# A change to a kernel

A Trainium2 kernel in raw Bass. Each change is traced through the code before it is run; then its result is given, and at the end why.

## The inputs

From the reference program:

~~~python
D_MODEL = 1024
BATCH = 1
SEQ = 256
DEPTH = 2
HEAD_DIM = 64
ROPE_THETA = 10000.0
LN_EPS = 1e-5
A_HEADS = 8
IDX_HEADS = 8
IDX_DIM = 32
DSA_TOPK = 256
DSA_QBLOCK = 128
B_HEADS = 8
B_GROUPS = ((128, 1), (512, 4), (2048, 16))
B_QBLOCK = 128
C_HEADS = 8
MOBA_BLOCK = 256
MOBA_TOPK = 3
MOBA_QCHUNK = 32
N_EXPERTS = 64
N_GROUPS = 8
TOPK_GROUPS = 4
TOP_K = 8
EXPERT_DIM = 256
SHARED_DIM = 256
ROUTED_SCALE = 2.5
ALPHA = (2 * DEPTH) ** 0.25
BETA = (8 * DEPTH) ** -0.25
IN_WIDTHS = (A_HEADS * HEAD_DIM, HEAD_DIM, HEAD_DIM, IDX_HEADS * IDX_DIM, IDX_DIM, IDX_HEADS,
             B_HEADS * HEAD_DIM, B_HEADS * HEAD_DIM, B_HEADS * HEAD_DIM,
             C_HEADS * HEAD_DIM, C_HEADS * HEAD_DIM, C_HEADS * HEAD_DIM,
             D_MODEL, D_MODEL, D_MODEL)
IN_WIDTH = sum(IN_WIDTHS)
kernel_name = 'hybrid_dsa_dilated_moba_moe_block'
F32 = jnp.float32
_drawn_inputs = setup_inputs
def setup_inputs(seed: int = 0) -> dict:
    key = jax.random.key(seed)
    ks = jax.random.split(key, 24)
    D, L = D_MODEL, DEPTH
    nrm = lambda k, shape, s: jax.random.normal(k, shape, F32) * s
    return {
        'x': nrm(ks[0], (BATCH, SEQ, D), 1.0),
        'c': nrm(ks[1], (BATCH, D), 1.0),
        'ada_w': nrm(ks[2], (L, D, 6 * D), 0.1 * D ** -0.5),
        'ada_b': nrm(ks[3], (L, 6 * D), 0.01),
        'w_in': nrm(ks[4], (L, D, IN_WIDTH), D ** -0.5),
        'ik_norm_g': 1.0 + nrm(ks[5], (L, IDX_DIM), 0.02),
        'ik_norm_b': nrm(ks[6], (L, IDX_DIM), 0.02),
        'w_br_a': nrm(ks[7], (L, A_HEADS * HEAD_DIM, D), (A_HEADS * HEAD_DIM) ** -0.5),
        'w_br_b': nrm(ks[8], (L, B_HEADS * HEAD_DIM, D), (B_HEADS * HEAD_DIM) ** -0.5),
        'w_br_c': nrm(ks[9], (L, C_HEADS * HEAD_DIM, D), (C_HEADS * HEAD_DIM) ** -0.5),
        'w_out': nrm(ks[10], (L, D, D), BETA * D ** -0.5),
        'ln1_g': 1.0 + nrm(ks[11], (L, D), 0.02),
        'ln1_b': nrm(ks[12], (L, D), 0.02),
        'w_router': nrm(ks[13], (L, D, N_EXPERTS), D ** -0.5),
        'router_bias': nrm(ks[14], (L, N_EXPERTS), 0.01),
        'w_gate': nrm(ks[15], (L, N_EXPERTS, D, EXPERT_DIM), D ** -0.5),
        'w_up': nrm(ks[16], (L, N_EXPERTS, D, EXPERT_DIM), D ** -0.5),
        'w_down': nrm(ks[17], (L, N_EXPERTS, EXPERT_DIM, D), BETA * EXPERT_DIM ** -0.5),
        'ws_gate': nrm(ks[18], (L, D, SHARED_DIM), D ** -0.5),
        'ws_up': nrm(ks[19], (L, D, SHARED_DIM), D ** -0.5),
        'ws_down': nrm(ks[20], (L, SHARED_DIM, D), BETA * SHARED_DIM ** -0.5),
        'ln2_g': 1.0 + nrm(ks[21], (L, D), 0.02),
        'ln2_b': nrm(ks[22], (L, D), 0.02),
    }
def setup_inputs(seed=0):
    import zlib
    import numpy as np
    out = dict(_drawn_inputs(seed))
    spreads = {}
    factors = {}
    for name, (base, spread) in spreads.items():
        noise = np.random.default_rng([zlib.crc32(name.encode()), seed]).standard_normal(out[name].shape)
        drawn = base * np.exp(spread * noise) if base else spread * noise
        out[name] = __import__('jax').numpy.asarray(drawn.astype(out[name].dtype))
    for name, factor in factors.items():
        out[name] = (out[name] * factor).astype(out[name].dtype)
    return out
~~~

## The kernel

This version passes the check below. Parts that the changes do not touch are left out, as marked.

~~~python
from contextlib import ExitStack
import concourse.bass as bass
from concourse import mybir
F32 = mybir.dt.float32
F32R = mybir.dt.float32r
ALU = mybir.AluOpType
ACT = mybir.ActivationFunctionType
AX = mybir.AxisListType
P = 128
NEG = -1.0e30
SELECTED = -5.0e29
LIMIT = 64
def build(nc, x, cT, ada_w, adaT_b, ada_b, w_in, ik_gb, w_br_a, w_br_b, w_br_c, w_out, ln_gb,
          w_router, router_bias, w_gate, w_up, w_down, ws_gate, ws_up, ws_down,
          ident_c, perm_c, rope_c, ropei_tok_c, mask_c, lnT_c, before_c, slot_c, out):
    L, D, WIN = w_in.shape
    S = x.shape[0]
    E, F = w_gate.shape[1], w_gate.shape[3]
    DH, IH, ID = 64, 8, 32
    KD = D // P
    KF = F // P
    NT = S // P
    SC = 512
# ... lines 24 to 30 left out
    KALL = sum(KEYS)
    A_Q, A_SMALL, B_Q, B_K, B_V, C_Q, C_K, C_V, G_A = 0, 512, 936, 1448, 1960, 2472, 2984, 3496, 4008
    SMALL = B_Q - A_SMALL
    assert WIN == G_A + 3 * D and D == 1024 and NT == 2 and F == 256
# ... lines 35 to 37 left out
    OWN_ADA = (4, 6, 5, 7, 10, 8, 11, 9)
    EVERY = 3 * KD // len(OWN_ADA)
    ada_with = [[[(l + 1, NEXT_ADA[n])] if n in NEXT_ADA and l + 1 < L else [] for n in GROUPS] for l in range(L)]
    own_ada = [[(l, j) for j in OWN_ADA] for l in range(L)]
    ada_order = [(0, j) for j in range(4)] + [a for l in range(L) for g in ada_with[l] + [own_ada[l]] for a in g]
    items = [(0, "ada", j) for j in range(4)]
    for l in range(L):
        for n, name in enumerate(GROUPS):
# ... lines 46 to 52 stand in the diff
    N_DMAS = {"sh_gu": 2, "ln": 2, "scratch": 0}
    start, landed, before_in = {}, {}, {}
# ... lines 55 to 61 stand in the diff
            owner[u] = it
        count[pos] += 16 * N_DMAS.get(it[1], 1)
        landed[it] = count[pos]
        pos = (pos + size) % UNITS
    WIN_AT = {"qa": A_Q, "small": A_SMALL, "qb": B_Q, "kb": B_K, "vb": B_V, "qc": C_Q, "kc": C_K, "vc": C_V}
    NROPE, NTOK, NIDX, NGB = 23, 6, NT * IH, 3 * KD
    CAP = 64
    NP = E // 2
    with ExitStack() as ctx:
        def sb(name, shape, dt=F32):
            return ctx.enter_context(nc.sbuf_tensor(name, shape, dt))
        def sem(name):
            return ctx.enter_context(nc.semaphore(name))
        pb = ctx.enter_context(nc.psum_tensor("pb", [P, 8, 512], F32))
        ring = sb("ring", [P, UNITS * UNIT])
        experts = sb("experts", [P, 2, 2, 3, KD * F])
        xs = sb("xs", [P, NT, D])
        with ExitStack() as shared:
# ... lines 80 to 82 left out
            acc = fp32("acc", [P, 2, SC])
            yacc = fp32("yacc", [P, NT, D])
            hbuf = fp32("hbuf", [P, 4 * S])
            eh = fp32("eh", [P, KF * S])
# ... lines 87 to 92 left out
        ident = sb("ident", [P, P])
        perm = sb("perm", [P, 2, P])
        rope = sb("rope", [P, 4, S])
        ropei_tok = sb("ropei_tok", [P, 2, NT, ID // 2])
        masks = sb("masks", [P, 3, KALL])
# ... lines 98 to 101 left out
        adaT_bias = sb("adaT_bias", [P, L, 4, KD])
        ikgb = sb("ikgb", [P, L, 2, ID])
        rbias = sb("rbias", [P, L, E])
        lnT = sb("lnT", [P, L, 2, 2, KD])
        turnT = sb("turnT", [P, 2, KD])
        silu_c = sb("silu_c", [P, 3, KD])
# ... lines 108 to 116 left out
        before = sb("before", [P, P])
# ... lines 118 to 122 left out
        at = [0]
        def part(*shape):
# ... lines 125 to 127 left out
            a = lend[:, at[0]:at[0] + n]
            at[0] += n
            assert at[0] <= 2 * 3 * KD * F
# ... lines 131 to 135 left out
        qT = [part(4, S) for _ in range(3)]
# ... lines 137 to 140 left out
        oT = [part(4, S) for _ in range(3)]
# ... lines 142 to 149 left out
        raw = eh[:].rearrange("p (a n) -> p a n", a=2)
# ... lines 151 to 153 left out
        ki_tmp = sb("ki_tmp", [P, NT, ID])
        ki_prod = sb("ki_prod", [P, 4, NT, ID // 2])
        ki_done = sb("ki_done", [P, 1])
        wi = sb("wi", [P, NT, IH])
        mv = sb("mv", [P, NT, 2])
        ve = small[:, 2:4]
# ... lines 160 to 173 stand in the diff
        gu_landed = [sem(f"gu_landed{i}") for i in range(2)]
        wd_landed = [sem(f"wd_landed{i}") for i in range(2)]
        gu_free = sem("gu_free")
        wd_free = sem("wd_free")
        gbias_landed = sem("gbias_landed")
        ada_landed = [sem(f"ada_landed{i}") for i in range(3)]
        silu_exp = sem("silu_exp")
        silu_den = sem("silu_den")
        ones_ready = sem("ones_ready")
        acc_ready = sem("acc_ready")
# ... lines 184 to 212 left out
        eg_ready = sem("eg_ready")
        merged_done = sem("merged_done")
        y_done = sem("y_done")
        var_ready = sem("var_ready")
        rstd_ready = sem("rstd_ready")
        norm_done = sem("norm_done")
# ... lines 219 to 225 stand in the diff
        placed = sem("placed")
        flag_ready = sem("flag_ready")
        def per_layer(name):
            return [sem(f"{name}{l}") for l in range(L)]
        a_gu, a_exp, a_h, a_down, a_yacc, a_chain = (per_layer(n) for n in (
            "all_gu", "all_exp", "all_h", "all_down", "all_yacc", "all_chain"))
# ... lines 232 to 235 left out
        sig_ready, h_tok_ready = per_layer("sig_ready"), per_layer("h_tok_ready")
# ... lines 237 to 244 left out
            def __init__(self, eng, s):
                self.eng, self.s, self.n, self.turn = eng, s, 0, 0
            def __call__(self, ins):
                ins.then_inc(self.s, 1)
                self.n += 1
                self.eng.wait_ge(self.s, self.turn + self.n)
# ... lines 251 to 258 stand in the diff
            eng.wait_ge(ring_landed[start[(l,) + item]], landed[(l,) + item])
        def scratch(l):
            a = ring_ap(l, ("scratch", 0))
            return (a[:, 0:D].rearrange("p (k s) -> p k s", k=KD),
                    a[:, D:D + F],
                    a[:, D + F:D + 2 * F],
                    a[:, D + 2 * F:D + 3 * F].rearrange("p (k s) -> p k s", k=KF),
# ... lines 266 to 268 left out
        def _(sp):
            def used(item):
# ... lines 271 to 273 left out
                if kind == "ada":
                    sp.wait_ge(acc_ready, ada_order.index((l, j)) + 1)
                elif kind in rope_at:
                    sp.wait_ge(proj_done, NROPE * l + rope_at[kind])
                elif kind in tok_at:
                    sp.wait_ge(tok_done, NTOK * l + tok_at[kind])
# ... lines 280 to 286 stand in the diff
                    sp.wait_ge(sh_gu_done, l + 1)
                elif kind == "router":
                    sp.wait_ge(router_done, l + 1)
                elif kind == "sh_d":
                    sp.wait_ge(sh_down, l + 1)
                else:
                    sp.wait_ge(norm_done, 2 * l + 2)
            def load_item(item):
# ... lines 295 to 297 left out
                for it in sorted(before_in[item], key=items.index):
                    used(it)
                dst, s = ring_ap(l, (kind, j)), ring_landed[start[item]]
                if kind == "ada":
                    sp.dma_start(dst.rearrange("p (k c) -> p k c", k=KD),
                                 ada_w[l, :, j * SC:(j + 1) * SC].rearrange("(p k) c -> p k c", k=KD)).then_inc(s, 16)
                elif kind in WIN_AT or kind == "gate":
                    c0 = WIN_AT[kind] if kind in WIN_AT else G_A + j * SC
                    w = SMALL if kind == "small" else SC
                    sp.dma_start(dst.rearrange("p (k c) -> p k c", k=KD)[:, :, 0:w],
                                 w_in[l, :, c0:c0 + w].rearrange("(p k) c -> p k c", k=KD)).then_inc(s, 16)
                elif kind == "br":
                    w, c0 = (w_br_a, w_br_b, w_br_c)[j // 2], (j % 2) * SC
                    sp.dma_start(dst.rearrange("p (b c) -> p b c", b=4),
                                 w[l, :, c0:c0 + SC].rearrange("(b p) c -> p b c", p=P)).then_inc(s, 16)
                elif kind == "wout":
                    sp.dma_start(dst.rearrange("p (k c) -> p k c", k=KD),
                                 w_out[l, :, j * SC:(j + 1) * SC].rearrange("(k p) c -> p k c", p=P)).then_inc(s, 16)
                elif kind == "ln":
                    for m in range(2):
                        sp.dma_start(dst[:, m * D:(m + 1) * D], ln_gb[l, j, m].partition_broadcast(P)).then_inc(s, 16)
                elif kind == "sh_gu":
                    for m, w in enumerate((ws_gate, ws_up)):
                        sp.dma_start(dst[:, m * UNIT:(m + 1) * UNIT], w[l].rearrange("(p k) c -> p (k c)", k=KD)).then_inc(s, 16)
                elif kind == "sh_d":
                    sp.dma_start(dst, ws_down[l].rearrange("(p k) c -> p (k c)", k=KF)).then_inc(s, 16)
                else:
                    sp.dma_start(dst[:, 0:KD * E], w_router[l].rearrange("(p k) c -> p (k c)", k=KD)).then_inc(s, 16)
            def load_pair(l, slot, e0, used=None):
                if used is not None:
                    sp.wait_ge(gu_free, used)
                for m, w in enumerate((w_gate, w_up)):
                    sp.dma_start(experts[:, slot, :, m, :],
                                 w[l, bass.ds(e0, 2)].rearrange("e (p k) c -> p e (k c)", k=KD)).then_inc(gu_landed[slot], 16)
                if used is not None:
                    sp.wait_ge(wd_free, used)
                sp.dma_start(experts[:, slot, :, 2, :],
                             w_down[l, bass.ds(e0, 2)].rearrange("e (p k) c -> p e (k c)", k=KF)).then_inc(wd_landed[slot], 16)
            EARLY = 2
            at = 0
            for l in range(L):
# ... lines 339 to 350 stand in the diff
                        load_item(items[at])
                        at += 1
                with sp.Fori(1, NP // 2) as i:
                    for slot in range(2):
                        load_pair(l, slot, i * 4 + 2 * slot, i * 2 + (NP * l + slot - 1))
            sp.wait_ge(norm_done, 2 * L)
            sp.dma_start(out.rearrange("(t p) d -> p t d", p=P), xs[:]).then_inc(out_stored, 16)
            sp.wait_ge(out_stored, 16)
        @block.gpsimd
        def _(pool):
            nc.gpsimd.memset(powc[:], -0.5).then_inc(pool_chain, 1)
            pool.wait_ge(pool_chain, 1)
            def rstd(n, t):
                o = slice(t, t + 1) if t is not None else slice(0, NT)
                pool.wait_ge(var_ready, n)
                nc.gpsimd.tensor_tensor(rs[:, o], ve[:, o], powc[:, o], ALU.pow).then_inc(rstd_ready, 1)
# ... lines 367 to 372 stand in the diff
                rstd(5 * l + 1, None)
                for i in range(HC):
                    pool.wait_ge(den_ready, HC * l + i + 1)
                    for t in range(NT):
                        a = lg[:, i % 4, KOFF[t]:KOFF[t] + KEYS[t]]
                        ins = nc.gpsimd.tensor_scalar(a, a, rden[:, i % 4, t:t + 1], 1.0, ALU.mult, ALU.mult)
# ... lines 379 to 382 left out
        def _(pe):
            mm = nc.tensor.matmul
            def transpose_x(n):
                for t in range(NT):
                    if n:
                        pe.wait_ge(xn_ready, 2 * (n - 1) + t + 1)
                    for k in range(KD):
                        o = (k % 2) * S + t * P
                        ins = nc.tensor.transpose(pb[:, k // 2, o:o + P], xs[:, t, k::KD], ident[:])
                        if k % 2 and t == NT - 1:
                            ins.then_inc(xT_done, 1)
            def contract(dst, lhs, rhs, n):
                for k in range(n):
                    ins = mm(dst, lhs(k), rhs(k), start=(k == 0), stop=(k == n - 1))
                return ins
            def modulation(l, j):
                a = ada_order.index((l, j))
                pe.wait_ge(acc_ready, a + 1)
# ... lines 401 to 409 left out
            def rotate_half(r, l):
# ... lines 411 to 413 left out
                mm(pb[:, 2 + r % 2, 0:S], perm[:, 1 if r in (5, 6) else 0, :], raw[:, r % 2, :], start=True, stop=True)\
                    .then_inc(perm_done, 1)
            def projections(l):
                r = turned_upto = 0
                for n, (name, blocks) in enumerate(zip(GROUPS, BLOCKS)):
                    mods = list(ada_with[l][n])
                    wait_item(pe, l, (name, 0))
                    w = ring_ap(l, (name, 0)).rearrange("p (k c) -> p k c", k=KD)
# ... lines 422 to 436 left out
                    if name in ("small", "vb", "vc"):
                        g = ("small", "vb", "vc").index(name)
# ... lines 439 to 460 left out
            def indexer(l):
                pe.wait_ge(ki_ready, l + 1)
                for t in range(NT):
                    ins = nc.tensor.transpose(pb[:, 7, S + t * P:S + (t + 1) * P], ki_tok[:, t * P:(t + 1) * P], ident[:])
# ... lines 465 to 487 left out
            def turn_probs(l, i):
# ... lines 489 to 491 left out
                for m in range(3):
                    ins = nc.tensor.transpose(pb[:, 2 + i % 2, m * P:(m + 1) * P], lg[:, i % 4, m * P:(m + 1) * P], ident[:])
# ... lines 494 to 515 left out
            def branches(l):
                pe.wait_ge(o_read, HC // 2 * (l + 1))
                for j in range(NGB):
                    br, k, n = j // KD, j % KD, j // 4
                    if j % 4 == 0:
                        wait_item(pe, l, ("gate", n))
                        wait_item(pe, l, ("br", n))
                        wg = ring_ap(l, ("gate", n)).rearrange("p (k c) -> p k c", k=KD)
                        wb = ring_ap(l, ("br", n)).rearrange("p (b c) -> p b c", b=4)
                    if j >= 2:
                        pe.wait_ge(merged_done, NGB * l + j - 1)
                    c = slice((k % 4) * P, (k % 4 + 1) * P)
                    contract(pb[:, 2 + j % 2, 0:S], lambda b: wb[:, b, c], lambda b: oT[br][:, b, :], 4)
                    contract(pb[:, j % 2, 0:S], lambda q: wg[:, q, c], lambda q: uT[:, q, :], KD).then_inc(gb_done, 1)
                    if j >= EVERY + 1 and (j - EVERY - 1) % EVERY == 0:
                        modulation(*own_ada[l][(j - EVERY - 1) // EVERY])
                modulation(*own_ada[l][-1])
# ... lines 533 to 543 stand in the diff
                wait_item(pe, l, ("router", 0))
                w = ring_ap(l, ("router", 0))[:, 0:KD * E].rearrange("p (k c) -> p k c", k=KD)
                pe.wait_ge(uT_lo, 2 * l + 2)
                pe.wait_ge(uT_hi, 2 * l + 2)
                for t in range(NT):
                    ins = contract(pb[:, 2, t * E:(t + 1) * E], lambda k: uT[:, k, t * P:(t + 1) * P], lambda k: w[:, k, :], KD)
                ins.then_inc(router_done, 1)
# ... lines 551 to 569 left out
            def shared_down(l):
                pe.wait_ge(sh_h, l + 1)
                wait_item(pe, l, ("sh_d", 0))
                down(ring_ap(l, ("sh_d", 0)).rearrange("p (k c) -> p k c", k=KF), sh_down)
# ... lines 574 to 588 left out
            def compact(l):
                for t in (1, 0):
                    if t == 0:
                        pe.wait_ge(sh_h, l + 1)
                    for k in range(KD):
                        o = (k % 4) * P
                        ins = nc.tensor.transpose(pb[:, 2 * t + k // 4, o:o + P], uT[:, k, t * P:(t + 1) * P], ident[:])
                    ins.then_inc(utok_done[l], 1)
                pe.wait_ge(utok_ready[l], NT)
                xg, _, h_tok, hgT, weigh = scratch(l)
# ... lines 599 to 607 left out
                def up(n, slot, landed):
                    pe.wait_ge(xg0_ready[l], n)
                    pe.wait_ge(gu_landed[slot], landed)
                    for k in range(KD):
                        if k == 4:
                            pe.wait_ge(xg1_ready[l], n)
                        for e in range(2):
                            ins = mm(pb[64 * e:64 * e + 64, 2, :], xg[:, k, CAP * e:CAP * (e + 1)],
                                     experts[:, slot, e, 0:2, k * F:(k + 1) * F], start=(k == 0), stop=(k == KD - 1))
                    ins.then_inc(gu_free, 1)
                def turn(n, read):
# ... lines 619 to 622 left out
                    for k in range(KF):
                        nc.tensor.transpose(pb[:, 3, k * P:(k + 1) * P], h_tok[:, k::KF], ident[:])
                    for t in range(NT):
                        ins = nc.tensor.transpose(pb[:, 3, S + t * P:S + (t + 1) * P], weigh[:, t, :], ident[:])
# ... lines 627 to 662 left out
                shared_down(l)
                step(0, 0, first=True)
                with pe.Fori(0, (NP - 4) // 2) as i:
                    step(i, 1)
                    step(i, 2)
                for p in range(NP - 3, NP):
# ... lines 669 to 682 stand in the diff
                mix_out(l)
                transpose_x(2 * l + 1)
                router(l)
                wait_item(pe, l, ("sh_gu", 0))
                w = ring_ap(l, ("sh_gu", 0)).rearrange("p (q k c) -> p q k c", q=2, k=KD)
                gate_or_up(0, w[:, 0])
# ... lines 689 to 692 left out
                with pe.If(crowded > 0):
                    all_tokens(l)
                with pe.Else():
                    compact(l)
        @block.scalar
        def _(act):
# ... lines 699 to 709 stand in the diff
                    act.wait_ge(xT_done, KD // 2 * n + k // 2 + 1)
                    ins = nc.scalar.activation(uT[:, k, :], pb[:, k // 2, (k % 2) * S:(k % 2 + 1) * S], ACT.Identity,
                                               scale=turnT[:, 0, k:k + 1], bias=turnT[:, 1, k:k + 1])
                ins.then_inc(uT_hi, 1)
            def rotary(l, r):
                act.wait_ge(proj_done, NROPE * l + r + 1)
# ... lines 716 to 726 left out
            def indexer(l):
# ... lines 728 to 730 left out
                for t in range(NT):
                    for h in range(IH):
# ... lines 733 to 735 left out
                        nc.scalar.activation(relu[:, i % 2, 0:KEYS[t]], pb[:, 4 + i % 2, 0:KEYS[t]], ACT.Relu,
                                             scale=float(ID) ** -0.5).then_inc(relu_ready, 1)
                        i += 1
            def soft(l, i):
                act.wait_ge(max_ready, HC * l + i + 1)
                for t in range(NT):
                    a = lg[:, i % 4, KOFF[t]:KOFF[t] + KEYS[t]]
                    ins = nc.scalar.activation(a, a, ACT.Exp, bias=negmax[:, i % 4, t:t + 1],
                                               accum_out=esum[:, i % 4, t:t + 1])
                ins.then_inc(exp_done, 1)
            def probs_out(l, i):
                act.wait_ge(pt_done, HC * l + i + 1)
# ... lines 748 to 762 stand in the diff
                cp(oT[br][:, hp % 4, :], pb[:, 4 + hp % 2, 0:S]).then_inc(o_read, 1)
            def all_tokens(l):
                with act.Fori(0, E // 4) as i:
                    for e in range(4):
# ... lines 767 to 773 stand in the diff
            def compact(l):
                xg, sig, _, hgT, _ = scratch(l)
                for t in (1, 0):
                    act.wait_ge(utok_done[l], NT - t)
                    cp(u_half[:, t, 0].rearrange("p k c -> p (k c)"), pb[:, 2 * t:2 * t + 2, :].rearrange("p b n -> p (b n)"))\
                        .then_inc(utok_hi[l], 1)
                def gathered(n):
                    act.wait_ge(xg_done[l], n * 2 - 1)
                    cp(xg[:, 0:4, :].rearrange("p k s -> p (k s)"), pb[:, 0, :]).then_inc(xg0_ready[l], 1)
# ... lines 783 to 789 stand in the diff
                    cp(hgT.rearrange("p k s -> p (k s)"), pb[:, 3, 0:F]).then_inc(hgT_ready[l], 1)
                    for half in range(2):
                        act.wait_ge(*((wd_free, i * 2 + (NP * l + q + 1)) if half else (y0_done[l], n)))
                        if not half:
                            act.wait_ge(unchoose_ready[l], n)
                        nc.scalar.mul(y_half[:, 0, half * 512:(half + 1) * 512], pb[:, half, :], gate_of[:, 0:1])\
# ... lines 796 to 803 left out
            for l in range(L):
                modulate_hi(2 * l)
                r = 0
                for blocks, tok in zip(BLOCKS, (None, 0, None, None, 1, None, None, 2)):
                    for _ in range(blocks):
                        rotary(l, r)
                        r += 1
                    if tok is not None:
                        token_rows(l, tok)
# ... lines 813 to 819 stand in the diff
                    if 2 <= i < HC + 2:
                        probs_out(l, i - 2)
                    if i >= 4 and i % 2 == 0:
                        heads_out(l, (i - 4) // 2)
                for j in range(NGB):
                    act.wait_ge(gb_done, NGB * l + j + 1)
# ... lines 826 to 839 stand in the diff
                    all_tokens(l)
                with act.Else():
                    compact(l)
        @block.vector
        def _(dve):
            v = nc.vector
            link = Chain(dve, dve_chain)
            v.memset(ones[:], 1.0).then_inc(ones_ready, 1)
            dve.wait_ge(silu_exp, 1)
            link(v.tensor_scalar(silu_c[:, 1, :], silu_c[:, 1, :], 1.0, None, ALU.add))
            link(v.reciprocal(silu_c[:, 2, :], silu_c[:, 1, :]))
            link(v.tensor_tensor(silu_c[:, 1, :], silu_c[:, 0, :], silu_c[:, 2, :], ALU.mult))
            evacuated = []
            def mod_evacuate(l, j):
                dve.wait_ge(mod_done, ada_order.index((l, j)) + 1)
                evacuated.append((l, j))
                piece, half = j // 2, j % 2
                if piece in (2, 5):
# ... lines 858 to 860 left out
                    a = g_bc[:, q, half * SC:(half + 1) * SC]
                    v.scalar_tensor_tensor(a, pb[:, 6, :], 1.0, a, ALU.add, ALU.add).then_inc(mod_read, 1)
                else:
                    q = (0, 1, None, 2, 3)[piece]
                    h = slice(64 * half, 64 * half + 64)
                    v.scalar_tensor_tensor(modT[h, l, q, :], pb[h, 7, q * KD:(q + 1) * KD], float(q % 2),
                                           adaT_bias[h, l, q, :], ALU.add, ALU.add).then_inc(mod_read, 1)
# ... lines 868 to 874 stand in the diff
                if chunks[0] == 0:
                    if n >= 2 and ada_order[n - 2] not in evacuated:
                        mod_evacuate(*ada_order[n - 2])
                    if (l, j) in own_ada[l]:
                        dve.wait_ge(landed_sem, value)
                    else:
                        wait_item(dve, l, ("ada", j))
                for k in chunks:
                    if k == 0:
                        ins = v.tensor_scalar(a, w[:, 0, :], silu_c[:, 1, 0:1], None, ALU.mult)
                    else:
                        ins = v.scalar_tensor_tensor(a, w[:, k, :], silu_c[:, 1, k:k + 1], a, ALU.mult, ALU.add)
                    if k < KD - 1:
                        link(ins)
                if chunks[-1] == KD - 1:
                    if n >= 2:
                        dve.wait_ge(mod_read, n - 1)
                    ins.then_inc(acc_ready, 1)
# ... lines 893 to 900 left out
            def prepare_turn(n):
# ... lines 902 to 907 left out
                else:
                    g = lnT[:, (n - 1) // 2, (n - 1) % 2]
# ... lines 910 to 916 left out
            def rotary(l, r):
# ... lines 918 to 921 left out
                v.tensor_tensor(ropetmp[:, 0, :], raw[:, r % 2, :], rope[:, q, :], ALU.mult)
                dve.wait_ge(perm_done, NROPE * l + r + 1)
                link(v.tensor_tensor(ropetmp[:, 1, :], pb[:, 2 + r % 2, 0:S], rope[:, q + 1, :], ALU.mult))
                v.tensor_tensor(ROPE_DST[r], ropetmp[:, 0, :], ropetmp[:, 1, :], ALU.add).then_inc(rope_done, 1)
            def indexer_keys(l):
# ... lines 927 to 948 left out
                v.tensor_tensor(ki_prod[:, 0], x1, ropei_tok[:, 0], ALU.mult)
                v.tensor_tensor(ki_prod[:, 1], x2, ropei_tok[:, 1], ALU.mult)
                v.tensor_tensor(ki_prod[:, 2], x2, ropei_tok[:, 0], ALU.mult)
                link(v.tensor_tensor(ki_prod[:, 3], x1, ropei_tok[:, 1], ALU.mult))
                dst = ki_tok[:, 0:NT * P].rearrange("p (t c i) -> p t c i", t=NT, c=4)
                for c in range(4):
                    v.tensor_tensor(dst[:, :, c, 0:H], ki_prod[:, 0], ki_prod[:, 1], ALU.subtract)
                    ins = v.tensor_tensor(dst[:, :, c, H:ID], ki_prod[:, 2], ki_prod[:, 3], ALU.add)
# ... lines 957 to 959 left out
            def indexer(l):
                i = 0
                for t in range(NT):
                    o = slice(KOFF[t], KOFF[t] + KEYS[t])
                    for h in range(IH):
                        dve.wait_ge(relu_ready, NIDX * l + i + 1)
                        other = masks[:, CAUSAL, o] if h == 0 else score[:, o]
# ... lines 967 to 979 left out
            def indexed_mask():
                link(v.tensor_scalar(masks[:, INDEXED, :], score, SELECTED, NEG, ALU.is_ge, ALU.mult))
                link(v.tensor_tensor(masks[:, INDEXED, :], masks[:, INDEXED, :], masks[:, CAUSAL, :], ALU.add))
            MASK_OF = (DILATED, CAUSAL, INDEXED)
            def logits(l, i):
# ... lines 985 to 987 left out
                link(v.scalar_tensor_tensor(lg[:, i % 4, :], pb[:, i % 2, 0:KALL], SCALE, masks[:, MASK_OF[i // 8], :],
# ... lines 989 to 996 left out
            def sigmoid_den(a, link=link):
                link(v.tensor_scalar(a, a, 1.0, None, ALU.add))
                link(v.reciprocal(a, a))
            def merge(l):
                for j in range(NGB):
# ... lines 1002 to 1009 left out
                    part = j % EVERY * 3
                    modulation_part(*own_ada[l][j // EVERY], range(part, min(part + 3, KD)))
                for a in own_ada[l][-2:]:
                    mod_evacuate(*a)
                dve.wait_ge(mod_read, ada_order.index(own_ada[l][-1]) + 1)
                dve.wait_ge(merged_done, NGB * (l + 1))
            PARTS = [(t, half) for half in range(2) for t in range(NT)]
            def norm(n, weighted=False):
                for t in range(NT):
                    for half in range(2):
# ... lines 1020 to 1022 left out
                        else:
                            dve.wait_ge(y_done, 4 * (n // 2) + 2 * t + half + 1)
                            gy = acc[:, half, :]
                            link(v.tensor_tensor(gy, pb[:, 4 + 2 * half + t, :], g_bc[:, n % 2, o], ALU.mult))
                        link(v.scalar_tensor_tensor(xs[:, t, o], xs[:, t, o], ALPHA, gy, ALU.mult, ALU.add))
                        link(v.bn_stats(stats[:, 2 * t + half, :], xs[:, t, o]))
# ... lines 1029 to 1031 left out
                    v.tensor_scalar(xs[:, t, :], xs[:, t, :], mv[:, t, 0:1], rs[:, t:t + 1], ALU.subtract, ALU.mult)\
                        .then_inc(xn_ready, 1)
                dve.wait_ge(xn_ready, 2 * n + 2)
            def affine(n):
                wait_item(dve, n // 2, ("ln", n % 2))
                if n < 2 * L - 1:
                    dve.wait_ge(xT_done, KD // 2 * (n + 2))
                ln_bc = ring_ap(n // 2, ("ln", n % 2)).rearrange("p (m d) -> p m d", m=2)
                for m, op in enumerate((ALU.mult, ALU.add)):
                    for t in range(NT):
                        ins = v.tensor_tensor(xs[:, t, :], xs[:, t, :], ln_bc[:, m, :], op)
# ... lines 1043 to 1046 left out
            def route(l):
                dve.wait_ge(er_ready, l + 1)
                sc, biased, gm, w = rt[:, 0], rt[:, 1], rt[:, 2], rt[:, 3]
                sigmoid_den(sc)
# ... lines 1051 to 1080 left out
                v.tensor_scalar(sel, w, 1.5 * NEG, None, ALU.is_lt).then_inc(chosen, 1)
                dve.wait_ge(chosen, l + 1)
                link(v.tensor_tensor(w, sel, sc, ALU.mult))
                link(v.tensor_reduce(gsum[:, 0, :], w, AX.X, ALU.add))
                link(v.reciprocal(gsum[:, 1, :], gsum[:, 0, :]))
                for t in range(NT):
                    ins = v.tensor_scalar(gates[:, t, :], w[:, t, :], gsum[:, 1, t:t + 1], 2.5, ALU.mult, ALU.mult)
# ... lines 1088 to 1094 stand in the diff
                sel = rt[:, 4]
                dve.wait_ge(placed, l + 1)
                link(v.scalar_tensor_tensor(place[:], pb[:, 3, 0:2 * E].rearrange("p (t e) -> p t e", t=NT), 1.0, sel,
                                            ALU.add, ALU.mult))
                v.tensor_scalar(place[:], place[:], -1.0, None, ALU.add)
                link(v.tensor_reduce(gsum[:, 0, 0:1], pb[:, 3, 2 * E:3 * E], AX.X, ALU.max))
                v.tensor_scalar(flag[:], gsum[:, 0, 0:1], float(LIMIT), None, ALU.is_gt).then_inc(flag_ready, 1)
                dve.wait_ge(flag_ready, l + 1)
            def column(a, t, e):
                return a[:].rearrange("p t e -> p (t e)")[:, bass.ds(e + t * E, 1)]
            def all_tokens(l):
                link = Chain(dve, a_chain[l])
                dve.wait_ge(sh_down, l + 1)
# ... lines 1108 to 1114 stand in the diff
                        dve.wait_ge(a_exp[l], i * 4 + (e + 1))
                        ffn_h(link, a_h[l])
                        dve.wait_ge(a_down[l], i * 4 + (e + 1))
                        dve.wait_ge(a_yacc[l], i * 4 + (e + 1))
                        for t, half in PARTS:
                            a = yacc[:, t, half * 512:(half + 1) * 512]
                            ins = v.scalar_tensor_tensor(a, pb[:, 4 + 2 * half + t, :], column(gates, t, i * 4 + e), a,
                                                         ALU.mult, ALU.add)
                        ins.then_inc(a_yacc[l], 1)
                    assert link.n == 4 * K
# ... lines 1125 to 1129 left out
            def compact(l):
                link = Chain(dve, c_chain[l])
                xg, sig, h_tok, _, weigh = scratch(l)
# ... lines 1133 to 1149 left out
                        for e in range(2):
                            ins = v.tensor_scalar(weigh[:, t, CAP * e:CAP * (e + 1)], slots[:], column(place, t, e0 + e),
                                                  column(gates, t, e0 + e), ALU.is_equal, ALU.mult)
                    ins.then_inc(weigh_ready[l], 1)
                def gathered(n):
                    dve.wait_ge(xg_done[l], n * 2)
                    v.tensor_copy(xg[:, 4:8, :].rearrange("p k s -> p (k s)"), pb[:, 1, :]).then_inc(xg1_ready[l], 1)
# ... lines 1157 to 1163 stand in the diff
                        gathered(n + 1)
                    if turn < NP - 2:
                        choice(e0 + 4, None)
                    dve.wait_ge(hgT_ready[l], n)
                    v.tensor_reduce(gate_of[:], pb[:, 3, F:2 * F], AX.X, ALU.add)
                    v.tensor_scalar(unchoose[:, q % 2, :], pb[:, 3, F:2 * F], 0.0, None, ALU.is_gt).then_inc(unchoose_ready[l], 1)
# ... lines 1170 to 1195 left out
            for l in range(L):
# ... lines 1197 to 1207 left out
                for n, blocks in enumerate(BLOCKS):
# ... lines 1209 to 1228 left out
                merge(l)
                prepare_turn(2 * l + 1)
                norm(2 * l)
                modulate(2 * l + 1)
                affine(2 * l)
                if l < L - 1:
# ... lines 1235 to 1241 stand in the diff
                with dve.If(crowded > 0):
                    all_tokens(l)
                with dve.Else():
                    compact(l)
                dve.wait_ge(yg_ready, l + 1)
                norm(2 * l + 1, weighted=True)
            affine(2 * L - 1)
def constants(S):
    import numpy as np
    P, NEG = 128, np.float32(-1.0e30)
    NT = S // P
# ... lines 1253 to 1256 left out
    rope = np.zeros((P, 4, S), np.float32)
    perm = np.zeros((P, 2, P), np.float32)
    for n, dim in enumerate((64, 32)):
        c, s = rope_tables(dim)
        h = dim // 2
        for p in range(P):
            rope[p, 2 * n], rope[p, 2 * n + 1] = c[:, p % h], s[:, p % h]
            if p % dim < h:
                perm[p + h, n, p] = -1.0
            else:
                perm[p - h, n, p] = 1.0
    c, s = rope_tables(32)
    ropei = np.stack([c.reshape(NT, P, 16), s.reshape(NT, P, 16)]).transpose(2, 0, 1, 3)
    masks = np.full((P, 2, P + S), NEG, np.float32)
    for t, off in ((0, 0), (1, P)):
# ... lines 1272 to 1274 left out
        masks[:, 0, off:off + P * (t + 1)] = np.where(d >= 0, np.float32(0), NEG)
# ... lines 1276 to 1278 left out
        masks[:, 1, off:off + P * (t + 1)] = np.where(count > 0, np.log(np.maximum(count, 1)), NEG)
    return {"ident": np.eye(P, dtype=np.float32), "perm": perm, "rope": rope,
            "ropei_tok": np.ascontiguousarray(ropei), "masks": masks,
            "before": np.triu(np.ones((P, P), np.float32), 1),
            "slots": np.tile(np.arange(64, dtype=np.float32), (P, 1))}
def kernel(**inputs):
# ... lines 1285 to 1288 left out
    g = {n: _np.asarray(a) for n, a in inputs.items()}
    L, D, KD = g["w_in"].shape[0], g["w_in"].shape[1], 8
# ... lines 1291 to 1293 left out
    arrays = {
        "x": g["x"][0], "cT": g["c"].reshape(128, KD), "ada_w": g["ada_w"],
        "adaT_b": _np.ascontiguousarray(ada_b[:, (0, 1, 3, 4)].transpose(2, 0, 1, 3)), "ada_b": g["ada_b"],
        "w_in": g["w_in"], "ik_gb": _np.stack([g["ik_norm_g"], g["ik_norm_b"]], 1),
        "w_br_a": g["w_br_a"], "w_br_b": g["w_br_b"], "w_br_c": g["w_br_c"], "w_out": g["w_out"],
# ... lines 1299 to 1302 left out
        "ident_c": c["ident"], "perm_c": c["perm"], "rope_c": c["rope"], "ropei_tok_c": c["ropei_tok"], "mask_c": c["masks"],
        "lnT_c": _np.ascontiguousarray(ln_gb.reshape(L, 2, 2, 128, KD).transpose(3, 0, 1, 2, 4)),
# ... lines 1305 to 1308 left out
    for name, a in arrays.items():
# ... lines 1310 to 1316 left out
~~~

## The check

Each version is built for the chip and then run in the instruction-level simulator with its race detector on. The run must end, and the outputs must be finite and agree with the reference within bounds. A version can fail by a data race, a semaphore race, a deadlock, NaN or inf, wrong values, a read of memory that it has not written, or a refusal by the build. The simulator fills memory that was never written with NaN and refuses most reads of bytes that still belong to an earlier tile. The race detector takes semaphore waits and drains, with what follows from them, as order. Queue order serves between TensorE's matmuls and transposes, except in the row-tile case below; on another engine it does not order a compute instruction's write after an earlier compute instruction's read, whatever the distance. It also counts as data races, when nothing orders them, two engines on one PSUM bank and 32-partition quadrant, reads included; two matmuls from different row tiles of one tiling mode into one bank and quadrant; and two Pool instructions in which different Q7 cores both read or both write the same 16 partitions, the cores being counted from each operand's start partition. A wait on an engine's compute instruction covers its earlier compute instructions. Most reads of SBUF or PSUM bytes last written under another tensor's name are refused, padding included.

## Change 1, to the kernel above

~~~diff
--- before.py
+++ after.py
@@ -46,7 +46,7 @@
             items += [(m, "ada", j) for m, j in ada_with[l][n]] + [(l, name, 0)]
         for n in range(6):
             items += [(l, "gate", n), (l, "br", n)]
-        items += [(l, "wout", 0), (l, "wout", 1), (l, "ln", 0), (l, "router", 0), (l, "sh_gu", 0), (l, "sh_d", 0),
+        items += [(l, "wout", 0), (l, "ln", 0), (l, "router", 0), (l, "sh_gu", 0), (l, "sh_d", 0),
                   (l, "ln", 1), (l, "scratch", 0)]
     UNITS, UNIT = 6, KD * F
     ONE_UNIT = ("br", "ln", "router", "sh_d", "scratch")
@@ -55,7 +55,7 @@
     owner, count, pos = [None] * UNITS, [0] * UNITS, 0
     for it in items:
         size = 1 if it[1] in ONE_UNIT else 2
-        pos = {("wout", 0): 0, ("ln", 1): 4}.get(it[1:], pos if pos + size <= UNITS else 0)
+        pos = {("gate", 0): 0, ("ln", 1): 4}.get(it[1:], pos if pos + size <= UNITS else 0)
         start[it] = pos
         before_in[it] = {owner[u] for u in range(pos, pos + size)} - {None}
         for u in range(pos, pos + size):
@@ -160,14 +160,15 @@
         rs = small[:, 4:6]
         gscore = sb("gscore", [P, 3, NT, 8])
         gsum = sb("gsum", [P, 2, NT])
+        FIRST_LOADS = [(ident[:], ident_c), (adaT_bias[:], adaT_b), (xs[:], x.rearrange("(t p) d -> p t d", p=P))]
         CONST_LOADS = [
-            (xs[:], x.rearrange("(t p) d -> p t d", p=P)), (ident[:], ident_c), (perm[:], perm_c), (lnT[:], lnT_c),
-            (rope[:], rope_c), (ropei_tok[:], ropei_tok_c), (masks[:, 0:2, :], mask_c), (adaT_bias[:], adaT_b),
+            (perm[:], perm_c), (lnT[:], lnT_c),
+            (rope[:], rope_c), (ropei_tok[:], ropei_tok_c), (masks[:, 0:2, :], mask_c),
             (before[:], before_c), (slots[:], slot_c),
             (ikgb[:].rearrange("p l a i -> p (l a i)"), ik_gb.rearrange("l a i -> (l a i)").partition_broadcast(P)),
             (rbias[:].rearrange("p l e -> p (l e)"), router_bias.rearrange("l e -> (l e)").partition_broadcast(P)),
         ]
-        N_CONSTS = len(CONST_LOADS)
+        first_landed = sem("first_landed")
         consts_landed = sem("consts_landed")
         c_landed = sem("c_landed")
         ring_landed = [sem(f"ring_landed{u}") for u in range(UNITS)]
@@ -219,7 +220,7 @@
         router_done = sem("router_done")
         er_ready = sem("er_ready")
         sh_gu_done = sem("sh_gu_done")
-        sh_exp = sem("sh_exp")
+        sh_sig = sem("sh_sig")
         sh_h = sem("sh_h")
         sh_down = sem("sh_down")
         chosen = sem("chosen")
@@ -251,8 +252,8 @@
         def ring_ap(l, item):
             o = start[(l,) + item] * UNIT
             return ring[:, o:o + UNIT * (1 if item[0] in ONE_UNIT else 2)]
-        def ada_buffer(l, m):
-            n = len(OWN_ADA) * l + m
+        def lent_buffer(l, m):
+            n = (len(OWN_ADA) + 1) * l + m
             a = experts[:, 0].rearrange("p e m n -> p (e m n)")[:, (n % 3) * KD * SC:(n % 3 + 1) * KD * SC]
             return a.rearrange("p (k c) -> p k c", k=KD), ada_landed[n % 3], 16 * (n // 3 + 1)
         def wait_item(eng, l, item):
@@ -280,7 +281,7 @@
                 elif kind in ("gate", "br"):
                     sp.wait_ge(gb_done, NGB * l + 4 * (j + 1))
                 elif kind == "wout":
-                    sp.wait_ge(y_done, 4 * l + 3 + j)
+                    sp.wait_ge(y_done, 4 * l + 3)
                 elif kind == "ln":
                     sp.wait_ge(norm_done, 2 * l + j + 1)
                 elif kind == "sh_gu":
@@ -339,12 +340,10 @@
                 end = items.index((l, "scratch", 0))
                 while at < end:
                     load_item(items[at])
-                    if items[at] == (l, "router", 0):
-                        sp.wait_ge(acc_ready, ada_order.index(own_ada[l][-1]) + 1)
-                        load_pair(l, 0, 0)
                     at += 1
                 at += 1
                 sp.wait_ge(y_done, 4 * (l + 1))
+                load_pair(l, 0, 0)
                 load_pair(l, 1, 2)
                 if l < L - 1:
                     for _ in range(EARLY):
@@ -367,6 +366,8 @@
             for l in range(L):
                 if l:
                     pool.wait_ge(norm_done, 2 * l)
+                else:
+                    pool.wait_ge(acc_ready, 4)
                 for m, piece in enumerate((2, 5)):
                     pool.dma_start(g_bc[:, m, :], ada_b[l, piece * D:(piece + 1) * D].partition_broadcast(P))\
                         .then_inc(gbias_landed, 16)
@@ -533,11 +534,13 @@
             def mix_out(l):
                 pe.wait_ge(merged_done, NGB * (l + 1))
                 pe.wait_ge(mod_read, ada_order.index(own_ada[l][-1]) + 1)
-                for half in range(2):
-                    wait_item(pe, l, ("wout", half))
-                for t in range(NT):
-                    for half in range(2):
-                        w = ring_ap(l, ("wout", half)).rearrange("p (k c) -> p k c", k=KD)
+                wait_item(pe, l, ("wout", 0))
+                left = ring_ap(l, ("wout", 0)).rearrange("p (k c) -> p k c", k=KD)
+                right, landed_sem, value = lent_buffer(l, len(OWN_ADA))
+                for t in range(NT):
+                    for half, w in enumerate((left, right)):
+                        if half and t == 0:
+                            pe.wait_ge(landed_sem, value)
                         contract(pb[:, 4 + 2 * half + t, :], lambda k: mergedT[:, k, t * P:(t + 1) * P],
                                  lambda k: w[:, k, :], KD).then_inc(y_done, 1)
             def router(l):
@@ -669,14 +672,16 @@
                     step(p // 2, p % 2, last=(p == NP - 1))
                 scatter(NP, (NP - 1) % 2, last=True)
             for l in range(L):
-                pe.wait_ge(consts_landed, 16 * N_CONSTS)
-                pe.wait_ge(ones_ready, 1)
                 if l == 0:
+                    pe.wait_ge(first_landed, 16 * len(FIRST_LOADS))
+                    pe.wait_ge(ones_ready, 1)
                     for j in range(4):
                         modulation(0, j)
                 transpose_x(2 * l)
                 pe.wait_ge(uT_lo, 2 * l + 1)
                 pe.wait_ge(uT_hi, 2 * l + 1)
+                if l == 0:
+                    pe.wait_ge(consts_landed, 16 * len(CONST_LOADS))
                 projections(l)
                 attention(l)
                 branches(l)
@@ -699,11 +704,13 @@
             def cp(dst, src):
                 return nc.scalar.copy(dst, src)
             act.dma_start(silu_c[:, 0, :], cT).then_inc(c_landed, 16)
+            for dst, src in FIRST_LOADS:
+                act.dma_start(dst, src).then_inc(first_landed, 16)
+            act.wait_ge(c_landed, 16)
+            nc.scalar.activation(silu_c[:, 1, :], silu_c[:, 0, :], ACT.Exp, scale=-1.0).then_inc(silu_exp, 1)
+            act.wait_ge(acc_ready, 3)
             for dst, src in CONST_LOADS:
                 act.dma_start(dst, src).then_inc(consts_landed, 16)
-            act.wait_ge(c_landed, 16)
-            nc.scalar.activation(silu_c[:, 1, :], silu_c[:, 0, :], ACT.Exp, scale=-1.0).then_inc(silu_exp, 1)
-            act.wait_ge(consts_landed, 16 * N_CONSTS)
             def modulate_hi(n):
                 act.wait_ge(turnT_ready, n + 1)
                 for k in range(KD // 2, KD):
@@ -748,15 +755,18 @@
                 if i >= 2:
                     act.wait_ge(pv_done, HC * l + i - 1)
                 cp(pT[:, i % 2, :], pb[:, 2 + i % 2, 0:KALL]).then_inc(pt_ready, 1)
-            def load_ada(l, m):
+            def lend_load(l, m):
                 if m >= 3:
                     act.wait_ge(acc_ready, ada_order.index(own_ada[l][m - 3]) + 1)
                 elif l:
                     act.wait_ge(gu_free, NP * l)
                     act.wait_ge(wd_free, NP * l)
-                a, s, _ = ada_buffer(l, m)
-                j = OWN_ADA[m]
-                act.dma_start(a, ada_w[l, :, j * SC:(j + 1) * SC].rearrange("(p k) c -> p k c", k=KD)).then_inc(s, 16)
+                a, s, _ = lent_buffer(l, m)
+                if m < len(OWN_ADA):
+                    src = ada_w[l, :, OWN_ADA[m] * SC:(OWN_ADA[m] + 1) * SC].rearrange("(p k) c -> p k c", k=KD)
+                else:
+                    src = w_out[l, :, SC:2 * SC].rearrange("(k p) c -> p k c", p=P)
+                act.dma_start(a, src).then_inc(s, 16)
             def heads_out(l, hp):
                 act.wait_ge(pv_done, HC * l + 2 * hp + 2)
                 br = (1, 2, 0)[hp // 4]
@@ -767,7 +777,7 @@
                         act.wait_ge(a_gu[l], i * 4 + (e + 1))
                         if e % 2:
                             act.sem_inc(gu_free, 1)
-                        nc.scalar.activation(eh[:], pb[:, 0, :], ACT.Exp, scale=-1.0).then_inc(a_exp[l], 1)
+                        nc.scalar.activation(eh[:], pb[:, 0, :], ACT.Sigmoid).then_inc(a_exp[l], 1)
                         if e % 2:
                             act.wait_ge(a_down[l], i * 4 + (e + 1))
                             act.sem_inc(wd_free, 1)
@@ -783,7 +793,7 @@
                 def step(i, q, last=False):
                     n = i * 2 + (q + 1)
                     act.wait_ge(gu_free, i * 2 + (NP * l + q + 1))
-                    nc.scalar.activation(sig, pb[:, 2, 0:F], ACT.Exp, scale=-1.0).then_inc(sig_ready[l], 1)
+                    nc.scalar.activation(sig, pb[:, 2, 0:F], ACT.Sigmoid).then_inc(sig_ready[l], 1)
                     if not last:
                         gathered(n + 1)
                     act.wait_ge(turned[l], n)
@@ -813,7 +823,7 @@
                     if r == 11 and tok is None:
                         indexer(l)
                 for m in range(3):
-                    load_ada(l, m)
+                    lend_load(l, m)
                 for i in range(HC + 3):
                     if i < HC:
                         soft(l, i)
@@ -826,14 +836,14 @@
                     if j >= 2:
                         act.wait_ge(merged_done, NGB * l + j - 1)
                     nc.scalar.activation(sg[:, j % 2, :], pb[:, j % 2, 0:S], ACT.Sigmoid).then_inc(eg_ready, 1)
-                    if j % EVERY == 0 and 3 <= j // EVERY + 2 < len(OWN_ADA):
-                        load_ada(l, j // EVERY + 2)
+                    if j % EVERY == 0 and 3 <= j // EVERY + 2 <= len(OWN_ADA):
+                        lend_load(l, j // EVERY + 2)
                 modulate_hi(2 * l + 1)
                 act.wait_ge(router_done, l + 1)
                 nc.scalar.activation(rt[:, 0, :, :], pb[:, 2, 0:NT * E].rearrange("p (t e) -> p t e", t=NT), ACT.Exp,
                                      scale=-1.0).then_inc(er_ready, 1)
                 act.wait_ge(sh_gu_done, l + 1)
-                nc.scalar.activation(eh[:], pb[:, 0, :], ACT.Exp, scale=-1.0).then_inc(sh_exp, 1)
+                nc.scalar.activation(eh[:], pb[:, 0, :], ACT.Sigmoid).then_inc(sh_sig, 1)
                 act.wait_ge(flag_ready, l + 1)
                 crowded = act.value_load(flag[0:1, 0:1], min_val=0, max_val=1)
                 with act.If(crowded > 0):
@@ -868,7 +878,7 @@
             def modulation_part(l, j, chunks):
                 n = ada_order.index((l, j))
                 if (l, j) in own_ada[l]:
-                    w, landed_sem, value = ada_buffer(l, OWN_ADA.index(j))
+                    w, landed_sem, value = lent_buffer(l, OWN_ADA.index(j))
                 else:
                     w = ring_ap(l, ("ada", j)).rearrange("p (k c) -> p k c", k=KD)
                 a = acc[:, n % 2, :]
@@ -1088,7 +1098,6 @@
                 link(ins)
             def ffn_h(link, done):
                 a = eh[:]
-                sigmoid_den(a, link)
                 link(v.tensor_tensor(a, a, pb[:, 0, :], ALU.mult))
                 v.tensor_tensor(hT.rearrange("p k n -> p (k n)"), a, pb[:, 1, :], ALU.mult).then_inc(done, 1)
             def crowding(l):
@@ -1108,7 +1117,7 @@
                 for t, half in PARTS:
                     ins = v.tensor_copy(yacc[:, t, half * 512:(half + 1) * 512], pb[:, 4 + 2 * half + t, :])
                 ins.then_inc(a_yacc[l], 1)
-                K = 3
+                K = 1
                 with dve.Fori(0, E // 4) as i:
                     for e in range(4):
                         link.turn = i * (4 * K)
@@ -1157,7 +1166,6 @@
                 def step(i, q, turn=0):
                     n, e0 = i * 2 + (q + 1), i * 4 + 2 * q
                     dve.wait_ge(sig_ready[l], n)
-                    sigmoid_den(sig, link)
                     link(v.tensor_tensor(sig, sig, pb[:, 2, 0:F], ALU.mult))
                     v.tensor_tensor(h_tok, sig, pb[:, 2, F:2 * F], ALU.mult).then_inc(h_tok_ready[l], 1)
                     if turn < NP - 1:
@@ -1235,7 +1243,7 @@
                     prepare_turn(2 * l + 2)
                 route(l)
                 crowding(l)
-                dve.wait_ge(sh_exp, l + 1)
+                dve.wait_ge(sh_sig, l + 1)
                 ffn_h(link, sh_h)
                 dve.wait_ge(sh_h, l + 1)
                 crowded = dve.value_load(flag[0:1, 0:1], min_val=0, max_val=1)
~~~

### Trace

1. The diff in order.
- items: ("wout",1) leaves the ring.
- Placement: gate 0 is forced to unit 0, where wout 0 was forced before.
- Loads: ident, adaT_bias and xs move to `first_landed`; nine remain on `consts_landed`.
- `sh_exp` becomes `sh_sig`.
- `ada_buffer` becomes `lent_buffer` with 9 turns per layer.
- SP: the wout release becomes y_done 4l+3, and load_pair(l,0,0) moves after y_done 4(l+1).
- Pool: g_bc loads wait for acc_ready 4 on layer 0.
- PE: mix_out takes its right half from experts slot 0; the constant waits are split.
- ACT: loads reordered, consts wait dropped, lend_load gains m=8, three Exp become Sigmoid.
- DVE: sigmoid_den leaves ffn_h and the compact step; K goes from 3 to 1.

2. Ring, layer 0. The `tok` tuple puts small, vb and vc at group places 1, 4 and 7, and BLOCKS has eight entries. Ada 0..3, eight groups and four next-layer ada make 16 items of two units, if NEXT_ADA holds four, as modulation of layer 1 needs. The last sits at 0-1 and pos is 2. Now gate0 is at 0-1, br0 2, gate1 3-4, br1 5, gate2 0-1, br2 2, gate3 3-4, br3 5, gate4 0-1, br4 2, gate5 3-4, br5 5. Then wout 0-1, ln0 2, router 3, sh_gu 4-5, sh_d 0, ln1 4, scratch 5. `before_in` is built from the owners, so gate0 waits for vc, wout for gate4 (gb_done 20), router for gate5 (24), sh_gu for gate5 and br5. Each wait names the true last reader.

3. Layer 1: groups at 0,2,4,0,2,4,0,2; pos 4; gate0 jumps to 0, whose owner is kc. br0 at 2 waits for vc; gate1 at 3-4 waits for vc and qc. Skipping units 4-5 leaves owner[4], owner[5] as qc, so no reader is lost. Could two loads on one start semaphore be in flight together? A second item with the same start covers that unit, and its release chain passes the first item's reader, which waited for landing. Counts stay exact.

4. Is wout released too early? y_done counts t0h0=1, t0h1=2, t1h0=3, t1h1=4. The left matrix is read at 1 and 3 only; sh_d (unit 0) waits for 3 in layer 0, 7 in layer 1. TensorE completes matmuls in order, so 4l+3 is right.

5. Unit 5 goes from sh_gu straight to scratch, which SP never loads. Who holds back the scratch writers? ACT passes `act.wait_ge(sh_gu_done, l + 1)` before compact, and DVE passes `sh_sig`, which ACT signals after that. PE is the reader itself. The size is D+3F = 1024+768 = 1792, within one unit of 2048. ln1 at 4 now waits for sh_gu_done on SP.

6. Does that wait close a cycle, since load_pair(l,0,0) now stands behind it? sh_gu_done needs the sh_gu load (gb_done 24), router and uT; none needs an expert. SP then waits y_done 4(l+1), already met by then, and loads pairs 0 and 1. The early items of layer 1 are qa at 0-1 (sh_d, wout) and small at 2-3 (ln0, router). sh_down precedes `step(0, 0, first=True)` on PE and asks for no later pair. No cycle.

7. Lent buffer. One buffer is 8·512 = 4096 elements; slot 0 holds 2·3·2048 = 12288, exactly three. m=8 gives n=8, buffer 2, value 48; layer 1 gives n=17, buffer 2, value 96. Layer 1 starts at n=9, buffer 0, value 64, the fourth load of that semaphore. The tallies agree.

8. When is m=8 issued? EVERY=3: j=3 gives m=3, j=15 gives 7, j=18 gives 8, j=21 gives 9, refused by `<=`. The load waits for acc_ready of own_ada[5], the last reader of buffer 2. DVE finishes that at j=17, needing mod_read for own_ada[3], whose PE modulation is at j=13. ACT has already issued eg_ready 17 and 18, so it cannot starve DVE.

9. mix_out: w_out[:, SC:2SC] with "(k p) c -> p k c" matches the ring's form for the left half. `if half and t == 0` waits before the first right matmul. Banks 4+2·half+t and the y_done order are unchanged. Overwriting: load_pair(l,0,0) follows y_done 4(l+1), covering the right matmuls; DVE's ada reads are covered since PE waited for mod_read of the last own ada.

10. Start-up. ACT issues c and the three first loads, then Exp with silu_exp, then waits acc_ready 3. That third increment needs mod_read 1, hence mod_done 1 from PE, which needs first_landed 48 and ones_ready. All are issued earlier. Nothing before it needs the nine constants. Pool's wait for acc_ready 4 needs DVE and PE, and through them SP's ada loads and ACT's first loads and silu_exp; g_bc is used by pieces 2 and 5, own ada, much later.

11. Who reads constants without the removed ACT wait? PE waits `16 * len(CONST_LOADS)` = 144 before projections. DVE's rope, masks, ikgb and rbias reads follow ACT or PE results of projections. lnT enters in the `else` of prepare_turn, for n≥1. adaT_bias on DVE follows mod_done, after first_landed. ident and xs in transpose_x are likewise covered. ACT's printed operands include no constant.

12. Sigmoid(x) replaces 1/(1+exp(-x)) in three places, each with sigmoid_den removed from its consumer; router keeps Exp with sigmoid_den(sc). Sigmoid from PSUM to SBUF is already run on `sg`. The values match. `link` after the first product still covers the product's read-after-write.

13. Chain counts. all_tokens: one link per expert, 4 per trip, turn i·(4·K)=4i, and `assert link.n == 4 * K` holds with K=1. In trip 1, expert 0, the wait is 4+1=5, right. The compact step loses two links as well; its loop and any turn setting stand in lines 1170 to 1195, left out and unchanged. The printed lines do not show whether a fixed count is there. The shared ffn_h uses a static chain, which counts itself.

14. WAR after removal: sig is rewritten by ACT only after gu_free of the next pair; h_tok n is written after hgT_ready n-1. The removed operations carried no wait for another engine.

15. Weighing: no printed line leads to a fault. The riskiest new access is PE's read of the right wout half in experts slot 0, closed by `pe.wait_ge(landed_sem, value)` before and `sp.wait_ge(y_done, 4 * (l + 1))` after. The residual doubt is the unseen compact chain count, which would give a build assertion or a hang. The forecast is a pass.

Verdict before the run: it passes the check (chance of passing: 83 in 100).

### Result

The version passed the check.

## Why change 1 passed

A near version deadlocked:

~~~text
DeadlockException: Deadlock detected!
simulate(): machine quiescent with 57 timeline(s) still parked — deadlock:
  core 0 I-220: parked on SemWait { wait: SyncWait { sync_type: semaphore, id: 163, ant_name: Some("sh_down"), wait_mode: sem_ge_imm, wait_value: Some(2), wait_reg: None }, receive_overhead_ns: 0 }
  core 0 I-3912: parked on SemWait { wait: SyncWait { sync_type: semaphore, id: 109, ant_name: Some("gu_landed0"), wait_mode: sem_ge_imm, wait_value: Some(544), wait_reg: None }, receive_overhead_ns: 29 }
[cut]
~~~

From that version to this one:

~~~diff
--- before.py
+++ after.py
@@ -56,5 +56,5 @@
     for it in items:
         size = 1 if it[1] in ONE_UNIT else 2
-        pos = {("ln", 1): 4}.get(it[1:], pos if pos + size <= UNITS else 0)
+        pos = {("gate", 0): 0, ("ln", 1): 4}.get(it[1:], pos if pos + size <= UNITS else 0)
         start[it] = pos
         before_in[it] = {owner[u] for u in range(pos, pos + size)} - {None}
@@ -221,5 +221,5 @@
         er_ready = sem("er_ready")
         sh_gu_done = sem("sh_gu_done")
-        sh_exp = sem("sh_exp")
+        sh_sig = sem("sh_sig")
         sh_h = sem("sh_h")
         sh_down = sem("sh_down")
@@ -844,5 +844,5 @@
                                      scale=-1.0).then_inc(er_ready, 1)
                 act.wait_ge(sh_gu_done, l + 1)
-                nc.scalar.activation(eh[:], pb[:, 0, :], ACT.Sigmoid).then_inc(sh_exp, 1)
+                nc.scalar.activation(eh[:], pb[:, 0, :], ACT.Sigmoid).then_inc(sh_sig, 1)
                 act.wait_ge(flag_ready, l + 1)
                 crowded = act.value_load(flag[0:1, 0:1], min_val=0, max_val=1)
@@ -1244,5 +1244,5 @@
                 route(l)
                 crowding(l)
-                dve.wait_ge(sh_exp, l + 1)
+                dve.wait_ge(sh_sig, l + 1)
                 ffn_h(link, sh_h)
                 dve.wait_ge(sh_h, l + 1)
~~~

The weak place is layer 1 on SP. `load_pair(l, 0, 0)` now stands behind every ring load up to `("ln", 1)`, so no ring load ahead of it may wait for work that needs pair 0.

With `("gate", 0): 0`, recounting layer 1 gives `wout` 0-1, `ln` 0 at 2, `router` 3, `sh_gu` 4-5, `sh_d` 0. `("ln", 1)` at unit 4 therefore waits only for `sh_gu_done`, which needs no expert. No ring load of layer 1 waits for layer 1's `sh_d`; layer 0's is waited for by layer 1's `qa`, which SP loads after both first pairs of layer 0.

The near version lacks that entry. Layer 1 enters `gate` 0 at 4-5, so `wout` lands at 4-5, `router` at 1, `sh_gu` at 2-3 and `sh_d` at 4. `("ln", 1)` is forced to 4, and SP runs `sp.wait_ge(sh_down, l + 1)`, value 2, ahead of `load_pair(1, 0, 0)`. The message shows that wait, and one on `gu_landed0` 544 = 17·32, the first slot 0 pair of layer 1. Likely PE holds the second, in an `up` ahead of `shared_down`; that call is left out. In near layer 0 `sh_d` is at 3 and unit 4 belongs to `wout`, so only layer 1 hangs.

The rule, from the code and message: a queue must not wait for a result that needs a load further down that queue.

On a chip. No chip run of this version is shown, and a pass in the simulator leaves that open.

The trace in hindsight. The forecast was right. Steps 2, 3 and 6 decided it, with the layout recounted and the SP chain followed to the pair loads. Step 6 has a gap: it says `sh_down` "asks for no later pair", but never asks whether `sh_down` needs pair 0. The near run shows that it does, and that the unit given to `sh_d` is what matters. Step 2 assumed that NEXT_ADA holds four, steps 13 and 14 leaned on left-out lines, and the pass settles the doubt about the compact chain count.

To carry over. When a load is moved behind others on one queue, work out for each layer which item's release each earlier load waits for, and check that none of those releases needs the moved load.
